# A change to a kernel

A Trainium2 kernel in raw Bass. Each change is traced through the code before it is run; then its result is given, and at the end why.

## The inputs

From the reference program:

~~~python
D_MODEL = 1024
BATCH = 1
SEQ = 256
DEPTH = 2
DEC_BATCH = 8
DEC_SEQ = 1
PAST_LEN = 256
PAGE_SIZE = 128
N_HEADS = 16
HEAD_DIM = D_MODEL // N_HEADS
MOBA_BLOCK = 256
MOBA_TOPK = 3
QUERY_CHUNK = 64
CONV_WIDTH = 31
D_FF = 2816
N_EXPERTS = 8
MOE_TOPK = 2
D_FF_EXPERT = 3584
EXPERT_GROUP = 128
N_ATTN_LAYERS = (DEPTH + 1) // 2
N_CONV_LAYERS = DEPTH // 2
LN_EPS = 1e-5
DEEPNORM_ALPHA = (2 * DEPTH) ** 0.25
DEEPNORM_BETA = (8 * DEPTH) ** -0.25
kernel_name = 'moba_conformer_moe_decoder_step'
~~~

The reference program's inputs, by name, type and shape:

~~~text
x_prompt: float32 [1, 256, 1024]
x_sample: float32 [8, 1, 1024]
cache_k: float32 [1, 20, 128, 16, 64]
cache_v: float32 [1, 20, 128, 16, 64]
state_conv: float32 [1, 8, 30, 1024]
page_table: int32 [8, 2]
c_prompt: float32 [1, 1024]
c_sample: float32 [8, 1024]
ada_w: float32 [2, 1024, 6144]
ada_b: float32 [2, 6144]
ln_g: float32 [2, 2, 1024]
ln_b: float32 [2, 2, 1024]
attn_w_qkv: float32 [1, 1024, 3072]
attn_w_o: float32 [1, 1024, 1024]
conv_w_pw1: float32 [1, 1024, 2048]
conv_b_pw1: float32 [1, 2048]
conv_w_dw: float32 [1, 31, 1024]
conv_b_dw: float32 [1, 1024]
conv_ln_g: float32 [1, 1024]
conv_ln_b: float32 [1, 1024]
conv_w_pw2: float32 [1, 1024, 1024]
conv_b_pw2: float32 [1, 1024]
ffn_w1: float32 [1, 1024, 2816]
ffn_w3: float32 [1, 1024, 2816]
ffn_w2: float32 [1, 2816, 1024]
moe_w_router: float32 [1, 1024, 8]
moe_b_router: float32 [1, 8]
moe_w1: float32 [1, 8, 1024, 3584]
moe_w3: float32 [1, 8, 1024, 3584]
moe_w2: float32 [1, 8, 3584, 1024]
~~~

## The kernel

This version passes the check below. Parts that the changes do not touch are left out, as marked.

~~~python
from contextlib import ExitStack
import concourse.bass as bass
from concourse import mybir
F32 = mybir.dt.float32
F32R = mybir.dt.float32r
I32 = mybir.dt.int32
U32 = mybir.dt.uint32
ALU = mybir.AluOpType
ACT = mybir.ActivationFunctionType
AX = mybir.AxisListType
P = 128
D = 1024
# ... lines 13 to 23 left out
NE = 8
FE = 3584
SMALL = 64
COLUMNS = 3 * NE
MAX_SMALL = NE
MAX_LARGE = 2 * T // (SMALL + 1)
LIST = MAX_SMALL + MAX_LARGE + 2
PE_TAPS = 13
DIAGS = 12
ALPHA = float(4.0 ** 0.25)
# ... lines 34 to 45 left out
CHUNKS = ((0, 2), (2, 2), (4, 2), (6, 1))
NCH = len(CHUNKS)
WBUF = 3
def expert_slots():
    slots = []
    for p in range(NCH + 1):
        if p < NCH:
# ... lines 53 to 57 left out
EXPERT_SLOTS = expert_slots()
ES = len(EXPERT_SLOTS)
LAST_W1 = [EXPERT_SLOTS.index(("w1", p, 2 * CHUNKS[p][1] - 1)) for p in range(NCH)]
LAST_W3 = [EXPERT_SLOTS.index(("w3", p, 2 * CHUNKS[p][1] - 1)) for p in range(NCH)]
TURN_AT = [n + 2 for n in LAST_W3]
TURN_HALVES = {n + b: (p, b) for p, n in enumerate(TURN_AT[:-1]) for b in range(2)}
ROWS_AT_SMALL = (ES - 7, ES - 6)
Y_AT = (2, 5)
FIRST_ROWS_AT, FIRST_COLS_AT = 4, 6
GATE_AT, GATE_ROWS_AT, NEXT_AT, GATHER_AT = 10, 24, 24, ES - 5
def build(nc, x_prompt, x_sample, cache_k, cache_v, state_conv, page_table, c_prompt, c_sample,
# ... lines 69 to 73 left out
    with ctx:
        def sb(name, shape, dt=F32, at=ctx):
            return at.enter_context(nc.sbuf_tensor(name, shape, dt))
        sems = {}
        def ev(name):
            if name not in sems:
                sems[name] = ctx.enter_context(nc.semaphore(name))
            return sems[name]
# ... lines 82 to 97 left out
        before = sb("before", [P, P])
        iota_slot = sb("iota_slot", [P, P])
        iota_e = sb("iota_e", [P, NE])
        iota_place = sb("iota_place", [P, LIST])
        column_v = sb("column_v", [P, COLUMNS])
        expert_v = sb("expert_v", [P, COLUMNS])
# ... lines 104 to 110 left out
        wr = sb("wr", [P, KC, NE])
        br = sb("br", [1, NE])
        pages_sb = sb("pages_sb", [1, NS * PAGES], I32)
# ... lines 114 to 188 left out
        moe = ExitStack()
# ... lines 190 to 199 left out
        logit = sb("logit", [P, 3, NE], at=moe)
# ... lines 201 to 203 left out
        dif = sb("dif", [P, 3], at=moe)
        edif = sb("edif", [P, 3], at=moe)
        gts = sb("gts", [P, 3, 2], at=moe)
        oh = sb("oh", [P, 2, 3, NE], at=moe)
        sel = sb("sel", [P, 3, NE], at=moe)
        rank_w = sb("rank_w", [P, 3, COLUMNS + 1], at=moe)
        gate_w = sb("gate_w", [P, 3, COLUMNS + 1], at=moe)
# ... lines 211 to 214 left out
        cnt = sb("cnt", [P, NE], at=moe)
        over = sb("over", [P, 5, NE], at=moe)
        base_s = sb("base_s", [P, NE], at=moe)
        listed = sb("listed", [P, COLUMNS], at=moe)
        scan = sb("scan", [P, 2, 2 * COLUMNS], at=moe)
        place = sb("place", [P, COLUMNS], at=moe)
        at_place = sb("at_place", [P, LIST, COLUMNS], at=moe)
        at_value = sb("at_value", [P, LIST, COLUMNS], at=moe)
# ... lines 223 to 228 stand in the diff
        h_tok_hi.append(sb("h_tok_hi2", [P, D], F32R, at=moe)[:, :])
        h_tok_lo.append(sb("h_tok_lo2", [P, D], F32R, at=moe)[:, :])
        hflat = hT[:, :, :].rearrange("p c t -> p (c t)")
        out_sb = hflat[:, 0:D]
        gsel_t = hflat[:, D:D + 384].rearrange("p (i n) -> p i n", i=3)
        gs = hflat[:, D + 384:D + 384 + T]
# ... lines 235 to 313 left out
        def wait_slot(eng, name):
            n = index[name]
            eng.wait_ge(slot_sem[n % RING], loaded[n])
        def norm_chunk(k):
            return k + 2
        psum_filled, psum_drained = ev("psum_filled"), ev("psum_drained")
        order = []
        where = {}
        block_ = ctx.enter_context(nc.Block())
        def items(eng, first, small, large):
# ... lines 324 to 337 stand in the diff
            c = slice((n % WBUF) * SLOTW, (n % WBUF + 1) * SLOTW)
            return w_hi_all[:, c], w_lo_all[:, c]
        h1_b, h3_b, out_b, t_b = (banks[:, i:i + 2, :] for i in (0, 2, 4, 6))
        x_b = banks[:, 0:4, :].rearrange("p b n -> p (b n)")
        def y_bank(k):
            return banks[:, 4 + k % 4, 0:T]
# ... lines 344 to 349 left out
        class Steps:
            def __init__(self, eng, sem):
                self.eng, self.sem, self.n, self.open = eng, sem, {}, {}
# ... lines 353 to 358 left out
            def add(self, sem, by):
                self.settle()
                self.eng.sem_inc(sem, by)
                self.n[id(sem)] = self.n.get(id(sem), 0) + by
            def reach(self, behind):
                self.eng.wait_ge(self.sem, self.n[id(self.sem)] - behind)
            def settle(self):
                for key, sem in self.open.items():
                    self.eng.wait_ge(sem, self.n[key])
                self.open = {}
            def announce(self, name):
                self.settle()
                self.eng.sem_inc(ev(name), 1)
        @block_.tensor
        def _(pe):
# ... lines 374 to 474 left out
            def norm(i, z, s, rest=(KC - 2, KC - 1), beside=(), between=None):
                for c in rest:
                    mean_chunk(i, z, c)
                first = 1 if between is None else 0
                for f in beside[:first]:
# ... lines 480 to 487 left out
                for f in beside[first:3]:
# ... lines 489 to 727 left out
            def rows_small(w, halves=range(2)):
                pe.wait_ge(ev("small_sel_ready"), w + 1)
                for b in halves:
                    for h, c0 in ((h_tok_hi, SMALL), (h_tok_lo, 0)):
                        for i, (t0, tn) in enumerate(TILES):
                            mm = pe.matmul(banks[:, b, :], sel_s[0:tn, i, c0:c0 + P], h[i][0:tn, b * 512:(b + 1) * 512],
                                           start=(c0 > 0 and i == 0), stop=(c0 == 0 and i == 2))
                    mm.then_inc(ev("small_rows_filled"), 1)
            def cols_small(w):
                pe.wait_ge(ev("small_rows_kept"), w + 1)
                for k in range(KC):
                    mm = pe.transpose(banks[:, 2 + k // 4, k % 4 * P:(k % 4 + 1) * P], out_sb[:, k * P:(k + 1) * P], ident[:, :])
                mm.then_inc(ev("small_x_filled"), 1)
# ... lines 741 to 771 left out
            def turn_small(w, p, halves=range(2)):
                pe.wait_ge(ev("moe_h3_kept"), NCH * w + p + 1)
# ... lines 774 to 778 left out
            def turn_large(w, p):
                pe.wait_ge(ev("moe_h3_kept"), NCH * w + p + 1)
# ... lines 781 to 788 left out
            def unit(w, n, x_passes, g_passes):
                kind, p, part = EXPERT_SLOTS[n]
                wide = CHUNKS[p][1]
                pe.wait_ge(ev("moe_lo_ready"), ES * w + n + 1)
                hi, lo = w_unit(n)
                if kind == "w2":
                    if part == 0:
                        pe.wait_ge(ev("moe_g_lo_ready"), NCH * w + p + 1)
                    last = 2 * wide - 1
                    for t in (2 * part, 2 * part + 1):
                        for b in range(2):
                            c = slice((t % 2) * 1024 + b * 512, (t % 2) * 1024 + (b + 1) * 512)
                            for i, (g, y) in enumerate(g_passes(p, t, hi[:, c], lo[:, c])):
                                mm = pe.matmul(out_b[:, b, :], g, y, start=(p == 0 and t == 0 and i == 0),
                                               stop=(p == NCH - 1 and t == 2 * last + 1 and i == len(g_passes(p, t, hi, lo)) - 1),
# ... lines 804 to 818 left out
                return (x, hi), (x, lo)
            def g_small(p, t, hi, lo):
                g = g_buf[:, p % 2, t * P:(t + 1) * P]
                return (g, hi), (g, lo)
            def x_large(k, hi, lo):
                return (x_m[:, 0, k, :], hi), (x_m[:, 0, k, :], lo), (x_m[:, 1, k, :], hi)
# ... lines 825 to 834 stand in the diff
                        pe.wait_ge(ev("moe_h3_kept"), NCH * w + 1 + (12, 24, 34).index(n))
                    unit(w, n, x_small, g_small)
                    if first and n == FIRST_ROWS_AT:
                        rows_large(None)
                    if first and n == FIRST_COLS_AT:
                        cols_large(None)
                    if n in Y_AT and not first:
                        y_part(w - 1, Y_AT.index(n))
                    if n == TURN_AT[0]:
                        if first:
                            pe.wait_ge(ev("large_x_ready"), 2)
                        else:
                            pe.wait_ge(ev("moe_y_added"), 4 * w)
                    if n in TURN_HALVES:
                        p, b = TURN_HALVES[n]
                        turn_small(w, p, (b,))
                    if n in ROWS_AT_SMALL:
# ... lines 852 to 858 stand in the diff
                        pe.wait_ge(ev("moe_g_lo_ready"), NCH * w + 2)
                        gate_rows(w)
                    if n == LAST_W3[2] + 1:
# ... lines 862 to 868 stand in the diff
                        pe.wait_ge(ev("large_x_ready"), 2 * d + 2)
                    if n in (8, 20, 32):
                        pe.wait_ge(ev("moe_h1_kept"), NCH * w + 1 + (8, 20, 32).index(n))
                    if n in (12, 24, 34):
                        pe.wait_ge(ev("moe_h3_kept"), NCH * w + 1 + (12, 24, 34).index(n))
                    unit(w, n, x_large, g_large)
                    if n in Y_AT:
                        y_part(w - 1, Y_AT.index(n))
                    if n in TURN_AT:
                        if n == TURN_AT[0]:
                            pe.wait_ge(ev("moe_y_added"), 4 * w)
                        turn_large(w, TURN_AT.index(n))
                    if n == GATE_ROWS_AT:
                        pe.wait_ge(ev("moe_g_lo_ready"), NCH * w + 2)
                        gate_rows(w)
                    if n == LAST_W3[2] + 1:
                        pe.wait_ge(ev("moe_gs_kept"), w + 1)
                    if n == GATHER_AT:
                        rows_large(d + 1)
                    if n == GATHER_AT + 1:
# ... lines 889 to 896 stand in the diff
            for half in range(2):
                pe.wait_ge(ev("y_ready"), half + 1)
                for i, (t0, tn) in enumerate(TILES):
                    bk = group(("y", half, i))
                    for c in range(4):
# ... lines 902 to 904 left out
        def _(act):
# ... lines 906 to 974 left out
            def exps(c):
                for hh in range(2):
                    act.wait_ge(ev("scores_ready"), 2 * c + hh + 1)
                    for i, cols in enumerate((slice(0, P), slice(P, 384))):
                        k = 2 * hh + i
                        last = act.activation(P_p[:, hh, cols], S_p[:, hh, cols], ACT.Exp, bias=st_p[:, 4 + k:5 + k],
                                              scale=0.125, accum_out=st_p[:, 8 + k:9 + k])
                        last.then_inc(ev("exps_ready"), 1)
# ... lines 983 to 1088 left out
            def cast(w, n):
                act.wait_ge(slot_sem[pos_of(n)], w * (16 * ES // RING) + moe_loaded(n))
                act.wait_ge(ev("moe_units_used"), ES * w + n + 1)
                act.copy(w_unit(n)[0], ring[:, pos_of(n), :]).then_inc(ev("moe_hi_ready"), 1)
            act.wait_ge(ev("u_stored"), 32)
            for i, (t0, tn) in enumerate(TILES):
# ... lines 1095 to 1098 left out
                if i == 0:
                    act.wait_ge(ev("top_ready"), 1)
                    act.activation(edif[:, :], dif[:, :], ACT.Exp).then_inc(ev("gate_exps_ready"), 1)
            def keep_rows_small(w):
                act.wait_ge(ev("small_rows_filled"), 2 * w + 2)
                act.copy(out_sb, flat(h1_b)).then_inc(ev("small_rows_kept"), 1)
            def keep_small(w):
                act.wait_ge(ev("small_x_filled"), w + 1)
                act.copy(x_s[:, :, :, :].rearrange("p k s n -> p (k s n)"), flat(h3_b)).then_inc(ev("small_x_ready"), 1)
# ... lines 1108 to 1113 left out
                at, _room = row_places(d)
                for n in range(2):
                    act.wait_ge(ev("large_x_filled"), (0 if d is None else 2 * d) + n + 1)
                    act.copy(x_m[:, n, :, :].rearrange("p k n -> p (k n)"), flat(at[n])).then_inc(ev("large_x_ready"), 1)
            def keep_out(w):
                act.wait_ge(ev("moe_units_used"), ES * w + WBUF + ES)
# ... lines 1120 to 1126 stand in the diff
                    if n == WBUF - 1 and not first:
                        keep_out(w - 1)
                    if first and n == FIRST_ROWS_AT + WBUF:
                        keep_rows_large(None)
                    if first and n == FIRST_COLS_AT + WBUF:
                        keep_large(None)
                    for p, (j, wide) in enumerate(CHUNKS):
                        if n == LAST_W1[p] + WBUF:
                            used(w, LAST_W1[p])
                            if not first or p:
                                act.wait_ge(ev("moe_gT_filled"), 2 * (NCH * w + p))
                            act.copy(h_rows[:, 0, 0:512 * wide], flat(h1_b)[:, 0:512 * wide]).then_inc(ev("moe_h1_kept"), 1)
                        if n == LAST_W3[p] + WBUF:
                            used(w, LAST_W3[p])
                            act.copy(h_rows[:, 1, 0:512 * wide], flat(h3_b)[:, 0:512 * wide]).then_inc(ev("moe_h3_kept"), 1)
# ... lines 1142 to 1155 stand in the diff
                    if n == WBUF - 1:
                        keep_out(w - 1)
                    for p, (j, wide) in enumerate(CHUNKS):
                        if n == LAST_W1[p] + WBUF:
                            used(w, LAST_W1[p])
                            act.wait_ge(ev("moe_gT_filled"), 2 * (NCH * w + p))
                            act.activation(h_rows[:, 0, 0:512 * wide], flat(h1_b)[:, 0:512 * wide], ACT.Silu).then_inc(ev("moe_h1_kept"), 1)
                        if n == TURN_AT[p] + WBUF:
                            act.wait_ge(ev("moe_gT_filled"), 2 * (NCH * w + p) + 2)
                            act.copy(g_buf[:, p % 2, 0:512 * wide], flat(t_b)[:, 0:512 * wide]).then_inc(ev("moe_g_hi_ready"), 1)
                            if p == NCH - 1:
                                keep_rows_large(d + 1)
                keep_large(d + 1)
            for n in range(WBUF):
# ... lines 1170 to 1177 stand in the diff
                for i, (t0, tn) in enumerate(TILES):
                    act.copy(y_rows[i][0:tn, half * 512:(half + 1) * 512], see(("y", half, i))[0:tn, :]).then_inc(ev("y_tok_ready"), 1)
        @block_.vector
        def _(dve):
            step = Steps(dve, ev("vector_step"))
            settle, announce = step.settle, step.announce
# ... lines 1184 to 1213 left out
            def split(name):
                q, n = split_no[name], index[name]
                size = stream[n][1][0][1]
                for u in range(UNITS):
# ... lines 1218 to 1220 left out
                    dve.tensor_tensor(w_lo[:, i, 0:e - o], ring[:, n % RING, o:e], w_hi[:, i, 0:e - o].bitcast(F32),
                                      ALU.subtract).then_inc(ev("w_lo_ready"), 1)
# ... lines 1223 to 1226 left out
            def low_halves(i, half):
                c = slice(4 * half, 4 * half + 4)
                dve.wait_ge(ev("h_hi_ready"), 2 * i + half + 1)
                step(dve.tensor_tensor(h_lo[:, c, :], hT[:, c, :], h_hi[:, c, :].bitcast(F32), ALU.subtract))
# ... lines 1231 to 1251 left out
            def norm_stream(n, z, stage, behind, beside):
# ... lines 1253 to 1271 left out
                for c in range(KC):
                    dve.wait_ge(hi_ready, norm_chunk(c))
                    step(dve.scalar_tensor_tensor(h_lo[:, c, 0:TP], hT[:, c, 0:TP], fuse_b[:, c, 0:1], h_hi[:, c, 0:TP].bitcast(F32),
                                                  ALU.add, ALU.subtract), lo_ready)
                    if c == 0:
                        step(dve.tensor_tensor(h_lo[:, :, TP:T], hT[:, :, TP:T], h_hi[:, :, TP:T].bitcast(F32), ALU.subtract), lo_ready)
# ... lines 1278 to 1309 left out
            def centre(i, z):
# ... lines 1311 to 1313 left out
                for part in range(PARTS):
                    c = slice(part * KC // PARTS, (part + 1) * KC // PARTS)
                    step(dve.tensor_tensor(z[:, c, :], z[:, c, :], mean.unsqueeze(1).to_broadcast([P, KC // PARTS, T]), ALU.subtract),
# ... lines 1317 to 1360 left out
            for half in range(2):
                s = slice(4 * half, 4 * half + 4)
                dve.wait_ge(ev("qkv_x_hi_ready"), 5 * half + 5)
                step(dve.tensor_tensor(h_lo[:, s, :], hT[:, s, :], h_hi[:, s, :].bitcast(F32), ALU.subtract), ev("qkv_x_lo_ready"))
# ... lines 1365 to 1419 left out
            def attend(c):
# ... lines 1421 to 1426 left out
                drained(dve.tensor_tensor(attn_lo[:, c, 0:TP], bk[:, 0:TP], attn_hi[:, c, 0:TP].bitcast(F32), ALU.subtract))
# ... lines 1428 to 1509 left out
            drained(dve.tensor_tensor(attn_lo[:, :, TP:T], bk, attn_hi[:, :, TP:T].bitcast(F32), ALU.subtract))
# ... lines 1511 to 1519 left out
            for m in range(FM):
# ... lines 1521 to 1530 left out
                if m % 2:
                    step.add(psum_drained, 4)
                    split_behind(f3)
                    for mm in (m - 1, m):
                        dve.wait_ge(ev("gm_hi_ready"), mm + 1)
                        step(dve.tensor_tensor(g_lo_f[:, mm, :], gm[:, mm % 2, :], g_hi_f[:, mm, :].bitcast(F32), ALU.subtract))
# ... lines 1537 to 1621 left out
            for p in range(4):
                c = slice(2 * p, 2 * p + 2)
                dve.wait_ge(ev("p2_x_hi_ready"), p + 1)
                step(dve.tensor_tensor(h_lo[:, c, :], hT[:, c, :], h_hi[:, c, :].bitcast(F32), ALU.subtract), ev("p2_x_lo_ready"))
# ... lines 1626 to 1642 left out
            def lower(w, n):
                dve.wait_ge(ev("moe_hi_ready"), ES * w + n + 1)
                hi, lo = w_unit(n)
                dve.tensor_tensor(lo, ring[:, pos_of(n), :], hi.bitcast(F32), ALU.subtract).then_inc(ev("moe_lo_ready"), 1)
# ... lines 1647 to 1660 left out
            step(dve.tensor_tensor(dif[:, :], top[:, :, 1], top[:, :, 0], ALU.subtract))
# ... lines 1662 to 1671 left out
            step(dve.tensor_scalar(dif[:, :], edif[:, :], 1.0, None, ALU.add))
            settle()
            step(dve.reciprocal(gts[:, :, 0], dif[:, :]))
# ... lines 1675 to 1677 left out
            for i in range(3):
                step(dve.tensor_scalar(gate_w[:, i, 0:NE], oh[:, 0, i, :], gts[:, i, 0:1], None, ALU.mult))
            settle()
            for i in range(3):
                step(dve.scalar_tensor_tensor(gate_w[:, i, 0:NE], oh[:, 1, i, :], gts[:, i, 1:2], gate_w[:, i, 0:NE],
                                              ALU.mult, ALU.add))
            settle()
            for g in range(1, 3):
                step(dve.tensor_copy(gate_w[:, :, g * NE:(g + 1) * NE], gate_w[:, :, 0:NE]))
            for i, (t0, tn) in enumerate(TILES):
                for half in range(2):
# ... lines 1689 to 1691 left out
                    drained(dve.tensor_tensor(h_tok_lo[i][0:tn, cols], bk[0:tn, :], h_tok_hi[i][0:tn, cols].bitcast(F32), ALU.subtract))
            bk = take("ranks")
            for i, (t0, tn) in enumerate(TILES):
                step(dve.scalar_tensor_tensor(rank_w[0:tn, i, 0:NE], bk[0:tn, 8 * i:8 * i + 8], 1.0, sel[0:tn, i, :],
                                              ALU.add, ALU.mult))
            settle()
            for i, (t0, tn) in enumerate(TILES):
                step(dve.tensor_scalar(rank_w[0:tn, i, 0:NE], rank_w[0:tn, i, 0:NE], -1.0, None, ALU.add))
            drained(dve.tensor_copy(cnt[:, :], bk[:, 24:32]))
            settle()
            small_step = ev("moe_small_step")
            dve.tensor_copy(rank_c[:, :], rank_w[:, :, 0]).then_inc(small_step, 1)
            dve.wait_ge(small_step, 1)
            dve.wait_ge(ev("moe_constants_ready"), 1)
            for i in range(3):
                last = dve.tensor_scalar(sel_s[:, i, :], iota_mid[:, :], rank_c[:, i:i + 1], None, ALU.is_equal)
            last.then_inc(ev("small_sel_ready"), 1)
# ... lines 1709 to 1712 left out
            step(dve.tensor_scalar(cnt[:, 0:1], cnt[:, 0:1], float(-SMALL), None, ALU.add))
            step(dve.tensor_scalar(rank_w[:, :, 0], rank_w[:, :, 0], float(-SMALL), None, ALU.add))
            settle()
            for i, least in enumerate((0, SMALL, P, P + SMALL, 2 * P)):
                step(dve.tensor_scalar(over[:, i, :], cnt[:, :], float(least), None, ALU.is_gt))
            settle()
            step(dve.tensor_tensor(listed[:, 0:NE], over[:, 0, :], over[:, 1, :], ALU.subtract))
            step(dve.tensor_tensor(base_s[:, :], over[:, 1, :], over[:, 3, :], ALU.add))
            step(dve.tensor_copy(listed[:, NE:2 * NE], over[:, 1, :]))
            step(dve.tensor_copy(listed[:, 2 * NE:3 * NE], over[:, 3, :]))
            step(dve.tensor_scalar(rank_w[:, :, 2 * NE:3 * NE], rank_w[:, :, 0:NE], float(-P), None, ALU.add))
            step(dve.tensor_copy(rank_w[:, :, NE:2 * NE], rank_w[:, :, 0:NE]))
            settle()
            step(dve.tensor_tensor(listed[:, 0:NE], listed[:, 0:NE], over[:, 2, :], ALU.add))
            step(dve.tensor_scalar(base_s[:, :], base_s[:, :], float(P), None, ALU.mult))
            settle()
            step(dve.tensor_tensor(listed[:, 0:NE], listed[:, 0:NE], over[:, 3, :], ALU.subtract))
            step(dve.tensor_tensor(rank_w[:, :, 0:NE], rank_w[:, :, 0:NE],
                                   base_s[:, :].unsqueeze(1).to_broadcast([P, 3, NE]), ALU.subtract))
            settle()
            step(dve.tensor_tensor(listed[:, 0:NE], listed[:, 0:NE], over[:, 4, :], ALU.add))
            settle()
            step(dve.tensor_copy(scan[:, 0, COLUMNS:], listed[:, :]))
            settle()
            a = 0
            while 1 << a < COLUMNS:
                step(dve.tensor_tensor(scan[:, 1 - a % 2, COLUMNS:], scan[:, a % 2, COLUMNS:],
                                       scan[:, a % 2, COLUMNS - (1 << a):2 * COLUMNS - (1 << a)], ALU.add))
# ... lines 1741 to 1749 stand in the diff
            settle()
            step(dve.tensor_scalar(place[:, :], place[:, :], -1.0, None, ALU.add))
            settle()
            step(dve.tensor_tensor(at_place[:, :, :], iota_place[:, :].unsqueeze(2).to_broadcast([P, LIST, COLUMNS]),
                                   place[:, :].unsqueeze(1).to_broadcast([P, LIST, COLUMNS]), ALU.is_equal))
            settle()
            for k, value in ((0, column_v), (1, expert_v)):
                step(dve.tensor_tensor(at_value[:, :, :], at_place[:, :, :],
                                       value[:, :].unsqueeze(1).to_broadcast([P, LIST, COLUMNS]), ALU.mult))
                settle()
                step(dve.tensor_reduce(list_f[:, k, :], at_value[:, :, :], AX.X, ALU.add))
# ... lines 1761 to 1777 stand in the diff
                    last = dve.tensor_scalar(sel_m[:, i, :], iota_slot[:, :], rank_m[:, i:i + 1], None, ALU.is_equal)
                last.then_inc(ev("large_sel_ready"), 1)
            def gated(iota, rank):
                for i in range(3):
                    last = dve.tensor_scalar(gsel_t[:, i, :], iota[:, :], rank[:, i:i + 1], gate_c[:, i:i + 1],
                                             ALU.is_equal, ALU.mult)
                last.then_inc(ev("moe_gsel_ready"), 1)
            def add_y(w, part):
                dve.wait_ge(ev("moe_y_filled"), 2 * w + part + 1)
                for b in range(2):
                    k = 4 * part + 2 * b
                    dve.tensor_tensor(zT[:, k:k + 2, :], zT[:, k:k + 2, :], banks[:, 4 + 2 * b:6 + 2 * b, 0:T], ALU.add)\
                       .then_inc(ev("moe_y_added"), 1)
# ... lines 1791 to 1797 stand in the diff
                    if not first and n in (Y_AT[0] + WBUF, Y_AT[1] + WBUF):
                        add_y(w - 1, (n - WBUF) // Y_AT[1])
                    if n == GATE_AT:
                        if first:
                            dve.tensor_copy(gate_c[:, :], gate_w[:, :, 0]).then_inc(small_step, 1)
# ... lines 1803 to 1817 stand in the diff
                            dve.wait_ge(ev("moe_gT_filled"), 2 * (NCH * w + p) + 2)
                            dve.tensor_tensor(g_cols[:, 0:256 * wide], g_cols[:, 0:256 * wide], t_b[:, 1, 0:256 * wide], ALU.mult)\
                               .then_inc(ev("moe_g_ready"), 1)
                        if n == min(TURN_AT[p] + WBUF + 2, ES - 2):
                            dve.wait_ge(ev("moe_g_hi_ready"), NCH * w + p + 1)
                            g = g_buf[:, p % 2, 0:512 * wide].rearrange("p (t s n) -> p t s n", s=2, n=SMALL)
                            dve.tensor_tensor(g[:, :, 1, :], g_cols[:, 0:256 * wide].rearrange("p (t n) -> p t n", n=SMALL),
                                              g[:, :, 0, :].bitcast(F32), ALU.subtract).then_inc(ev("moe_g_lo_ready"), 1)
            def large(d, w):
                for n in range(ES):
                    lower(w, n)
                    if n in (Y_AT[0] + WBUF, Y_AT[1] + WBUF):
# ... lines 1830 to 1836 stand in the diff
                        gated(iota_slot, rank_m)
                    if n == GATE_ROWS_AT + WBUF:
                        keep_gates(w)
# ... lines 1840 to 1846 stand in the diff
                            dve.wait_ge(ev("moe_units_used"), ES * w + WBUF + LAST_W3[p] + 1)
                            dve.wait_ge(ev("moe_h1_kept"), NCH * w + p + 1)
                            dve.tensor_tensor(rows, rows, flat(h3_b)[:, 0:512 * wide], ALU.mult).then_inc(ev("moe_h3_kept"), 1)
                        if n == min(TURN_AT[p] + WBUF + 1, ES - 2):
# ... lines 1851 to 1859 stand in the diff
            step(dve.tensor_tensor(t8[:, :, :], zT[:, :, TP:T], adaT[:, 1, 5 * KC:6 * KC, 1:9], ALU.mult))
            settle()
            for c in range(KC):
                step(dve.scalar_tensor_tensor(zT[:, c, 0:TP], zT[:, c, 0:TP], col(1, 5, c), xT[:, c, 0:TP], ALU.mult, ALU.add))
                step(dve.tensor_tensor(zT[:, c, TP:T], xT[:, c, TP:T], t8[:, c, :], ALU.add), ev("ln_chunk_ready"))
            rstd_ready(4, zT[:, :, :])
# ... lines 1866 to 1874 left out
        def _(sp):
            sp.dma_start(c_rows[0:1, :], c_prompt).then_inc(ev("c_loaded"), 16)
            sp.dma_start(c_rows[1:9, :], c_sample).then_inc(ev("c_loaded"), 16)
            def stream_loads(n):
                _name, loads, _who = stream[n]
                for at, width, kn, src, _page in loads:
                    dst = ring[:, n % RING, at:at + width].rearrange("p (k n) -> p k n", k=kn)
                    sp.dma_start(dst, src).then_inc(slot_sem[n % RING], 16)
            stream_loads(0)
            sp.dma_start(kx_tok, x_prompt[0].rearrange("(i p) d -> p i d", p=P)).then_inc(ev("x_loaded"), 16)
            sp.dma_start(kx_s[0:NS, :], x_sample[:, 0, :]).then_inc(ev("x_loaded"), 16)
            stream_loads(1)
            for dst, src in (
# ... lines 1888 to 1897 left out
                sp.dma_start(dst, src).then_inc(ev("params_loaded"), 16)
            for n in range(2, RING):
                stream_loads(n)
            sp.dma_start(pages_sb[:, :], page_table.rearrange("(o n) g -> o (n g)", o=1)).then_inc(ev("pages_loaded"), 16)
            sp.dma_start(wr[:, :, :], moe_w_router[0].rearrange("(k p) e -> p k e", p=P)).then_inc(ev("router_loaded"), 16)
            sp.dma_start(br[:, :], moe_b_router).then_inc(ev("router_loaded"), 16)
            def ring_free(n):
                if n >= RING:
                    name, _loads, who = stream[n - RING]
                    if who == "dve":
                        sp.wait_ge(ev("key_slots_used"), name[1] + 1)
                    elif who == "split":
                        sp.wait_ge(ev("w_lo_ready"), UNITS * (split_no[name] + 1))
                    else:
                        sp.wait_ge(*used[n - RING])
            phys_of = {}
            for n, (_name, loads, _who) in enumerate(stream):
# ... lines 1915 to 1917 left out
                for at, width, kn, src, page in loads:
                    if page is None:
                        dst = ring[:, n % RING, at:at + width].rearrange("p (k n) -> p k n", k=kn)
                    else:
                        seq, g = page
                        if (seq, g) not in phys_of:
                            sp.wait_ge(ev("pages_loaded"), 16)
                            i = seq * PAGES + g
                            phys_of[seq, g] = sp.value_load(pages_sb[0:1, i:i + 1], min_val=0, max_val=src.shape[0] - 1)
                        phys = phys_of[seq, g]
                        dst = ring[:, n % RING, at:at + width]
                        src = src[bass.ds(phys, 1)].rearrange("o s h d -> (o s) (h d)")
                    sp.dma_start(dst, src).then_inc(slot_sem[n % RING], 16)
            def expert_load(e, s):
                kind, p, part = EXPERT_SLOTS[s]
                j, wide = CHUNKS[p]
                if kind == "w2":
                    f0 = j * 512 + part * 256
                    src = moe_w2[0][bass.ds(e, 1), f0:f0 + 256, :].rearrange("o (k p) n -> p (o k) n", p=P)
                else:
                    w = moe_w1 if kind == "w1" else moe_w3
                    rows = SLOTW // (512 * wide) * P
                    src = w[0][bass.ds(e, 1), part * rows:(part + 1) * rows, j * 512:(j + wide) * 512].rearrange("o (k p) n -> p (o k) n", p=P)
                dst = ring[:, pos_of(s), :].rearrange("p (k n) -> p k n", n=src.shape[-1])
                sp.dma_start(dst, src).then_inc(slot_sem[pos_of(s)], 16)
            def expert(e, w, s):
                sp.wait_ge(ev("moe_lo_ready"), ES * w + s - RING + 1)
                expert_load(e, s)
            for s in range(ES):
                if s < RING:
                    ring_free(NPRE + s)
                    expert_load(0, s)
# ... lines 1950 to 1962 stand in the diff
                    sp.wait_ge(ev("y_tok_ready"), 3 * half + i + 1)
                    dst = y_prompt[0, t0:t0 + tn, cols] if i < 2 else y_sample[:, 0, cols]
                    sp.dma_start(dst, y_rows[i][0:tn, cols]).then_inc(ev("y_stored"), 16)
            sp.wait_ge(ev("y_stored"), 16 * 6)
        @block_.gpsimd
        def _(pool):
# ... lines 1969 to 1982 left out
            do(pool.iota(iota_e[:, :], pattern=[[1, NE]], base=0, channel_multiplier=0, allow_small_or_imprecise_dtypes=True))
            do(pool.iota(iota_place[:, :], pattern=[[1, LIST]], base=0, channel_multiplier=0, allow_small_or_imprecise_dtypes=True))
            do(pool.iota(column_v[:, :], pattern=[[1, COLUMNS]], base=0, channel_multiplier=0, allow_small_or_imprecise_dtypes=True))
            do(pool.iota(expert_v[:, :], pattern=[[0, 3], [1, NE]], base=0, channel_multiplier=0, allow_small_or_imprecise_dtypes=True))
# ... lines 1987 to 2064 left out
~~~

## The check

Each version is built for the chip and then run in the instruction-level simulator with its race detector on. The run must end, and the outputs must be finite and agree with the reference within bounds. A version can fail by a data race, a semaphore race, a deadlock, NaN or inf, wrong values, a read of memory that it has not written, or a refusal by the build. The simulator fills memory that was never written with NaN and refuses most reads of bytes that still belong to an earlier tile. The race detector takes semaphore waits and drains, with what follows from them, as order. Queue order serves between TensorE's matmuls and transposes, except in the row-tile case below; on another engine it does not order a compute instruction's write after an earlier compute instruction's read, whatever the distance. It also counts as data races, when nothing orders them, two engines on one PSUM bank and 32-partition quadrant, reads included; two matmuls from different row tiles of one tiling mode into one bank and quadrant; and two Pool instructions in which different Q7 cores both read or both write the same 16 partitions, the cores being counted from each operand's start partition. A wait on an engine's compute instruction covers its earlier compute instructions. Most reads of SBUF or PSUM bytes last written under another tensor's name are refused, padding included.

## Change 1, to the kernel above

~~~diff
--- before.py
+++ after.py
@@ -223,6 +223,7 @@
         n_items = sb("n_items", [P, 4], I32, at=moe)
         column_of = sb("column_of", [P, LIST], I32, at=moe)
         expert_of = sb("expert_of", [P, LIST], I32, at=moe)
+        turn_of = sb("turn_of", [P, 2, LIST], I32, at=moe)
         list_f = sb("list_f", [P, 2, LIST], at=moe)
         h_tok_hi = [h_hi[:, :, :].rearrange("p c t -> p (c t)")[:, i * D:(i + 1) * D] for i in range(2)]
         h_tok_lo = [h_lo[:, :, :].rearrange("p c t -> p (c t)")[:, i * D:(i + 1) * D] for i in range(2)]
@@ -324,14 +325,13 @@
             first()
             eng.wait_ge(ev("moe_list_ready"), 1)
             n_small = eng.value_load(n_items[0:1, 0:1], min_val=0, max_val=MAX_SMALL)
-            with eng.Fori(0, MAX_SMALL) as d:
+            n_large = eng.value_load(n_items[0:1, 1:2], min_val=0, max_val=MAX_LARGE)
+            with eng.Fori(0, max(MAX_SMALL, MAX_LARGE)) as d:
+                with eng.If(n_large > d):
+                    large(d, eng.value_load(turn_of[0:1, 0, bass.ds(d, 1)], min_val=1, max_val=LIST))
+                eng.nop()
                 with eng.If(n_small > d):
-                    small(d)
-                eng.nop()
-            n_large = eng.value_load(n_items[0:1, 1:2], min_val=0, max_val=MAX_LARGE)
-            with eng.Fori(0, MAX_LARGE) as d:
-                with eng.If(n_large > d):
-                    large(d, eng.value_load(n_items[0:1, 0:1], min_val=0, max_val=MAX_SMALL))
+                    small(d + 1, eng.value_load(turn_of[0:1, 1, bass.ds(d, 1)], min_val=1, max_val=LIST))
                 eng.nop()
             return eng.value_load(n_items[0:1, 3:4], min_val=0, max_val=LIST)
         def w_unit(n):
@@ -825,10 +825,10 @@
             def g_large(p, t, hi, lo):
                 g, g_low = g_buf[:, p % 2, t * P:(t + 1) * P], g_buf[:, p % 2, 1024 + t * P:1024 + (t + 1) * P]
                 return (g, hi), (g, lo), (g_low, hi)
-            def small(w, first=False):
+            def small(q, w, first=False):
                 for n in range(ES):
                     if n == 0:
-                        pe.wait_ge(ev("small_x_ready"), w + 1)
+                        pe.wait_ge(ev("small_x_ready"), q + 1)
                     if n in (8, 20, 32):
                         pe.wait_ge(ev("moe_h1_kept"), NCH * w + 1 + (8, 20, 32).index(n))
                     if n in (12, 24, 34):
@@ -852,7 +852,7 @@
                         b = ROWS_AT_SMALL.index(n)
                         if b == 0:
                             pe.wait_ge(ev("moe_h1_kept"), NCH * (w + 1))
-                        rows_small(w + 1, (b,))
+                        rows_small(q + 1, (b,))
                     if n == TURN_AT[-1]:
                         turn_small(w, NCH - 1)
                     if n == GATE_ROWS_AT:
@@ -862,7 +862,7 @@
                         pe.wait_ge(ev("moe_gs_kept"), w + 1)
                     if n == GATHER_AT + 1:
                         pe.wait_ge(ev("moe_h3_kept"), NCH * (w + 1))
-                        cols_small(w + 1)
+                        cols_small(q + 1)
             def large(d, w):
                 for n in range(ES):
                     if n == 0:
@@ -889,8 +889,7 @@
                         cols_large(d + 1)
             rows_small(0)
             cols_small(0)
-            last = items(pe, lambda: small(0, first=True), lambda d: small(d + 1),
-                         lambda d, n_small: large(d, n_small + d + 1))
+            last = items(pe, lambda: small(0, 0, first=True), small, large)
             y_part(last, 0)
             y_part(last, 1)
             norm(4, zT, hT, range(KC))
@@ -1120,7 +1119,7 @@
                 act.copy(out_sb, flat(out_b)).then_inc(ev("moe_out_kept"), 1)
             def used(w, n):
                 act.wait_ge(ev("moe_units_used"), ES * w + WBUF + n + 1)
-            def small(w, first=False):
+            def small(q, w, first=False):
                 for n in range(ES):
                     if not first or n >= WBUF:
                         cast(w, n)
@@ -1142,14 +1141,14 @@
                         if n == TURN_AT[p] + WBUF:
                             act.wait_ge(ev("moe_gT_filled"), 2 * (NCH * w + p) + 1)
                             if p == NCH - 1:
-                                keep_rows_small(w + 1)
+                                keep_rows_small(q + 1)
                             act.activation(g_cols[:, 0:256 * wide], t_b[:, 0, 0:256 * wide], ACT.Silu).then_inc(ev("moe_silu_ready"), 1)
                         if n == min(TURN_AT[p] + WBUF + 2, ES - 2):
                             act.wait_ge(ev("moe_g_ready"), NCH * w + p + 1)
                             g = g_buf[:, p % 2, 0:512 * wide].rearrange("p (t s n) -> p t s n", s=2, n=SMALL)
                             act.copy(g[:, :, 0, :], g_cols[:, 0:256 * wide].rearrange("p (t n) -> p t n", n=SMALL))\
                                .then_inc(ev("moe_g_hi_ready"), 1)
-                keep_small(w + 1)
+                keep_small(q + 1)
             def large(d, w):
                 for n in range(ES):
                     cast(w, n)
@@ -1170,8 +1169,7 @@
                 cast(0, n)
             keep_rows_small(0)
             keep_small(0)
-            last = items(act, lambda: small(0, first=True), lambda d: small(d + 1),
-                         lambda d, n_small: large(d, n_small + d + 1))
+            last = items(act, lambda: small(0, 0, first=True), small, large)
             keep_out(last)
             norm(4, zT[:, :, :], hT[:, :, :])
             for half in range(2):
@@ -1741,9 +1739,10 @@
                 settle()
                 a += 1
             total = scan[:, a % 2, COLUMNS:]
-            n_all, n_small = total[:, COLUMNS - 1:COLUMNS], total[:, NE - 1:NE]
+            n_all, n_small, n_large = total[:, COLUMNS - 1:COLUMNS], total[:, NE - 1:NE], dif[:, 0:1]
             step(dve.tensor_copy(n_items[:, 0:1], n_small))
             step(dve.tensor_tensor(n_items[:, 1:2], n_all, n_small, ALU.subtract))
+            step(dve.tensor_tensor(n_large, n_all, n_small, ALU.subtract))
             step(dve.tensor_scalar(n_items[:, 2:3], n_all, 1.0, None, ALU.add))
             step(dve.tensor_copy(n_items[:, 3:4], n_all))
             step(dve.tensor_tensor(place[:, :], total, listed[:, :], ALU.mult))
@@ -1761,17 +1760,26 @@
                 settle()
             step(dve.tensor_copy(column_of[:, :], list_f[:, 0, :]))
             step(dve.tensor_copy(expert_of[:, :], list_f[:, 1, :]))
+            settle()
+            for k, count in ((0, n_small), (1, n_large)):
+                step(dve.tensor_scalar(list_f[:, k, :], iota_place[:, :], float(k), count, ALU.add, ALU.min))
+            settle()
+            for k in range(2):
+                step(dve.scalar_tensor_tensor(turn_of[:, k, :], list_f[:, k, :], 1.0, iota_place[:, :], ALU.add, ALU.add))
             announce("moe_list_ready")
-            def select_small(w):
-                dve.wait_ge(ev("small_rows_filled"), 2 * w)
-                c = dve.value_load(column_of[0:1, bass.ds(w - 1, 1)], min_val=0, max_val=COLUMNS - 1)
+            def select_small(q):
+                dve.wait_ge(ev("small_rows_filled"), 2 * q)
+                c = dve.value_load(column_of[0:1, bass.ds(q - 1, 1)], min_val=0, max_val=COLUMNS - 1)
                 dve.tensor_copy(rank_c[:, :], rank_w[:, :, bass.ds(c, 1)].rearrange("p i o -> p (i o)")).then_inc(small_step, 1)
-                dve.wait_ge(small_step, 2 * w + 1)
+                dve.wait_ge(small_step, 2 * q + 1)
                 for i in range(3):
                     last = dve.tensor_scalar(sel_s[:, i, :], iota_mid[:, :], rank_c[:, i:i + 1], None, ALU.is_equal)
                 last.then_inc(ev("small_sel_ready"), 1)
-            def select_large(d, w):
-                c = dve.value_load(column_of[0:1, bass.ds(w - 1, 1)], min_val=0, max_val=COLUMNS - 1)
+            def large_column(d):
+                return dve.value_load(column_of[0:1, bass.ds(d + dve.value_load(n_items[0:1, 0:1], min_val=0, max_val=MAX_SMALL), 1)],
+                                      min_val=0, max_val=COLUMNS - 1)
+            def select_large(d):
+                c = large_column(d)
                 dve.tensor_copy(rank_m[:, :], rank_w[:, :, bass.ds(c, 1)].rearrange("p i o -> p (i o)")).then_inc(ev("moe_large_step"), 1)
                 dve.wait_ge(ev("moe_large_step"), 2 * d + 1)
                 for i in range(3):
@@ -1791,7 +1799,7 @@
             def keep_gates(w):
                 dve.wait_ge(ev("moe_gs_filled"), w + 1)
                 dve.tensor_copy(gs, banks[:, 7, 0:T]).then_inc(ev("moe_gs_kept"), 1)
-            def small(w, first=False):
+            def small(q, w, first=False):
                 for n in range(ES):
                     if not first or n >= WBUF:
                         lower(w, n)
@@ -1803,15 +1811,15 @@
                             dve.wait_ge(small_step, 2)
                         else:
                             dve.wait_ge(ev("moe_gs_filled"), w)
-                            c = dve.value_load(column_of[0:1, bass.ds(w - 1, 1)], min_val=0, max_val=COLUMNS - 1)
+                            c = dve.value_load(column_of[0:1, bass.ds(q - 1, 1)], min_val=0, max_val=COLUMNS - 1)
                             dve.tensor_copy(gate_c[:, :], gate_w[:, :, bass.ds(c, 1)].rearrange("p i o -> p (i o)")).then_inc(small_step, 1)
-                            dve.wait_ge(small_step, 2 * w + 2)
+                            dve.wait_ge(small_step, 2 * q + 2)
                         gated(iota_twice, rank_c)
                     if n == GATE_ROWS_AT + WBUF:
                         keep_gates(w)
                     if n == NEXT_AT:
                         dve.wait_ge(ev("moe_gsel_ready"), w + 1)
-                        select_small(w + 1)
+                        select_small(q + 1)
                     for p, (j, wide) in enumerate(CHUNKS):
                         if n == min(TURN_AT[p] + WBUF + 1, ES - 2):
                             dve.wait_ge(ev("moe_silu_ready"), NCH * w + p + 1)
@@ -1830,7 +1838,7 @@
                         add_y(w - 1, (n - WBUF) // Y_AT[1])
                     if n == GATE_AT:
                         dve.wait_ge(ev("moe_gs_filled"), w)
-                        c = dve.value_load(column_of[0:1, bass.ds(w - 1, 1)], min_val=0, max_val=COLUMNS - 1)
+                        c = large_column(d)
                         dve.tensor_copy(gate_c[:, :], gate_w[:, :, bass.ds(c, 1)].rearrange("p i o -> p (i o)"))\
                            .then_inc(ev("moe_large_step"), 1)
                         dve.wait_ge(ev("moe_large_step"), 2 * d + 2)
@@ -1840,7 +1848,7 @@
                     if n == NEXT_AT:
                         dve.wait_ge(ev("moe_gsel_ready"), w + 1)
                         dve.wait_ge(ev("large_rows_filled"), 2 * d + 2)
-                        select_large(d + 1, w + 1)
+                        select_large(d + 1)
                     for p, (j, wide) in enumerate(CHUNKS):
                         rows = h_rows[:, 0, 0:512 * wide]
                         if n == LAST_W3[p] + WBUF:
@@ -1851,9 +1859,8 @@
                             dve.wait_ge(ev("moe_g_hi_ready"), NCH * w + p + 1)
                             dve.tensor_tensor(g_buf[:, p % 2, 1024:1024 + 512 * wide], flat(t_b)[:, 0:512 * wide],
                                               g_buf[:, p % 2, 0:512 * wide].bitcast(F32), ALU.subtract).then_inc(ev("moe_g_lo_ready"), 1)
-            select_large(0, dve.value_load(n_items[0:1, 0:1], min_val=0, max_val=MAX_SMALL) + 1)
-            last = items(dve, lambda: small(0, first=True), lambda d: small(d + 1),
-                         lambda d, n_small: large(d, n_small + d + 1))
+            select_large(0)
+            last = items(dve, lambda: small(0, 0, first=True), small, large)
             add_y(last, 0)
             add_y(last, 1)
             dve.drain()
@@ -1950,13 +1957,16 @@
                 else:
                     expert(0, 0, s)
             sp.wait_ge(ev("moe_list_ready"), 1)
-            n_more = sp.value_load(n_items[0:1, 3:4], min_val=0, max_val=LIST)
-            with sp.Fori(0, LIST - 1) as i:
-                with sp.If(n_more > i):
-                    e = sp.value_load(expert_of[0:1, bass.ds(i, 1)], min_val=0, max_val=NE - 1)
-                    for s in range(ES):
-                        expert(e, i + 1, s)
-                sp.nop()
+            n_small = sp.value_load(n_items[0:1, 0:1], min_val=0, max_val=MAX_SMALL)
+            n_large = sp.value_load(n_items[0:1, 1:2], min_val=0, max_val=MAX_LARGE)
+            with sp.Fori(0, max(MAX_SMALL, MAX_LARGE)) as d:
+                for k, count, at in ((0, n_large, n_small + d), (1, n_small, d)):
+                    with sp.If(count > d):
+                        e = sp.value_load(expert_of[0:1, bass.ds(at, 1)], min_val=0, max_val=NE - 1)
+                        w = sp.value_load(turn_of[0:1, k, bass.ds(d, 1)], min_val=1, max_val=LIST)
+                        for s in range(ES):
+                            expert(e, w, s)
+                    sp.nop()
             for half in range(2):
                 cols = slice(half * 512, (half + 1) * 512)
                 for i, (t0, tn) in enumerate(TILES):
~~~

### Trace

1. The diff, hunk by hunk.
- Allocation: new I32 `turn_of` [P, 2, LIST]. With T = 264 (256 prompt plus 8 sample tokens), MAX_LARGE = 528 // 65 = 8, LIST = 18, so 144 bytes per partition.
- `items`: one loop of 8 trips, `large(d, turn_of[0,d])` then `small(d+1, turn_of[1,d])`.
- PE, ACT and DVE `small(q, w)`: q counts small items, w counts all items. `small_x_ready`, `rows_small`, `cols_small`, `keep_rows_small`, `keep_small`, `select_small` and `small_step` move to q. Apart from `moe_small_step` (that is `small_step`) and `moe_large_step`, which stays on d, every per-item `moe_*` count stays on w.
- DVE list building: `n_large` is written into `dif[:, 0:1]`, `list_f` is reused, and `turn_of` is written.
- `large_column(d)` reads `column_of[d + n_small]`; `select_large` loses w.
- SP: the same interleaved order, expert from `expert_of[at]`, w from `turn_of`.

2. Are the turn values right? `list_f[k,d] = min(d + k, count)` and `turn_of = list_f + 1 + d`. So turn_of[0,d] = min(d, n_small) + 1 + d and turn_of[1,d] = min(d+1, n_large) + 1 + d.
- n_small=2, n_large=3: large0 w=1, small(1) w=2, large1 w=3, small(2) w=4, large2 w=2+1+2=5.
- n_small=3, n_large=1: large0 w=1, small(1) w=2, small(2) w=1+1+1=3, small(3) w=4.
- Both sequences are consecutive and end at n_all, which `items` returns from `n_items[3]`.
- The largest value loaded is at most 16, inside `max_val=LIST`.

3. Is the new list code ordered and legal? The `n_large` write into `dif` follows the `reciprocal` read of `dif`, with several `settle()` calls between them. The ACT read of `dif` comes before `edif` exists, and DVE consumes `edif` earlier. The new `settle()` separates the copies out of `list_f` from its overwrite, the second `settle()` separates that write from its read, and `announce` settles before it raises `moe_list_ready`. The scalars are one immediate and one F32 [P,1] pointer. The I32 output from fp32 values has the same form as the `n_items` writes. All operands start at partition 0. `turn_of` is fully written before any engine passes `moe_list_ready`.

4. Are the indices in bounds? `select_large(d+1)` reads index d+1+n_small, at most 8+8=16 < 18. SP reads `n_small + d`, at most 15. `select_small(q+1)` reads index q, at most 8. Smalls occupy places 0..n_small-1 and larges follow, as in the old `w - 1`.

5. Do the q-counters agree?
- `small_step` is 1 before the loop, 2 at the first GATE_AT, and `select_small(1)` waits for 3. Item q waits for 2q+2 and `select_small(q+1)` for 2q+3. Only smalls increment it.
- `small_sel_ready`, `small_rows_filled` (2 per item), `small_rows_kept`, `small_x_filled` and `small_x_ready` each advance per small item, and every changed wait uses q.
- The large-only counters stay on d.

6. Is any small-only semaphore still counted by w? The `moe_*` semaphores are checked against both bodies:
- `moe_h1_kept`: ACT increments it in small (`act.copy(h_rows[:, 0 ...`) and in large (Silu into `h_rows`).
- `moe_h3_kept`: ACT increments it in small, DVE in large.
- `moe_g_hi_ready` and `moe_g_lo_ready`: both bodies.
- `moe_gsel_ready`, `moe_gs_kept` and `moe_y_added`: both bodies.
- `moe_g_ready`: incremented only by `dve.tensor_tensor(g_cols..., t_b[:, 1 ...], ALU.mult).then_inc(ev("moe_g_ready"), 1)` in DVE `small`. The printed DVE `large` increments `moe_large_step`, `moe_h3_kept` and `moe_g_lo_ready` and not this one.
- `moe_silu_ready`: incremented only by `act.activation(g_cols..., ACT.Silu).then_inc(ev("moe_silu_ready"), 1)` in ACT `small`. ACT `large`, printed in full, increments `moe_h1_kept` and `moe_g_hi_ready` only.

The two waits on these are context lines, left unchanged:
`dve.wait_ge(ev("moe_silu_ready"), NCH * w + p + 1)` and `act.wait_ge(ev("moe_g_ready"), NCH * w + p + 1)`.
In the old order all smalls ran first, so w equalled the small count. That is no longer so.

7. The counts, run by hand with NCH = 4, n_large ≥ 1 and n_small ≥ 1.
- small(0,0): `moe_silu_ready` reaches 4, and the DVE waits for 1..4 are met. `moe_g_ready` reaches 4.
- large(0, w=1): neither semaphore moves.
- small(q=1, w=2), p=0: ACT performs the Silu and `moe_silu_ready` becomes 5. DVE waits for 4·2+0+1 = 9.
- ACT then reaches `TURN_AT[0] + WBUF + 2` and waits for `moe_g_ready` ≥ 9, which stands at 4. Only the blocked DVE can raise it.
- ACT cannot issue another Silu and DVE cannot multiply. PE stops at `moe_g_lo_ready` or `moe_lo_ready`, and SP stops at `moe_lo_ready`. Nothing can advance on any schedule.

8. Do the inputs reach that case? There are 528 assignments over 8 experts, mean 66, against SMALL = 64.
- Expert 0 has `cnt - SMALL` left after the first item. A remainder of 1..64 lists a small. An expert with 1..64 tokens lists a small, and one with 129..192 tokens lists a large and a small.
- An expert among 1..7 with 65..128 tokens lists a large.
- n_large = 0 needs the seven others at 64 or fewer, with expert 0 holding 80..128.
- n_small = 0 needs expert 0 at 64 or fewer and all the others in 65..128, apart from empty experts and much larger counts.
- Both are narrow cases. The routing counts are not printed, but a mix is by far the likely one.

9. Can a race come earlier, in large(0) directly after small(0), or at the entry of small(1)? A small-to-large transition existed already. What is new is large-to-small, up to p=0.
- PE enters with `small_x_ready` ≥ 2, raised at the end of ACT small(0). `x_s` is a buffer of its own and is read only by smalls.
- PE's first writes to `h1_b` and `h3_b` follow `rows_large` and `cols_large(d+1)`. Their banks come from `row_places`, which is left out. PE small does not wait on `large_x_ready` at n=0. If `at[n]` overlaps `h1_b`, the read by `keep_large(d + 1)` still precedes ACT's `cast(w, 0)`, and `unit` waits on `moe_lo_ready`, which follows `moe_hi_ready` of that cast. A wait on that instruction covers ACT's earlier ones.
- `out_sb` holds the small rows until `cols_small(1)`. `keep_out` waits on `moe_units_used` of later units, so it comes after that.
- ACT's `h_rows` write waits on `moe_gT_filled`, which is counted by w. DVE's multiply on those rows precedes `turn_large` through `moe_h3_kept`.
- `gate_c` is rewritten after `moe_gs_filled` ≥ w.
- ACT's Silu writes `g_cols`. Its last reader raised `moe_g_lo_ready`, which PE awaited before the turn that ACT waits for.
- ACT reads `t_b[:, 0]`, bank 6, after the large's DVE read of `t_b`. That read reaches ACT through `moe_g_lo_ready`, PE's w2 units and `moe_gT_filled`.
The printed lines order each of these.

10. Weighing. The mismatch of steps 6 and 7 stops the run on every schedule once a small follows a large, and step 8 makes that order very probable. A build refusal of the nested `value_load` or of register pressure is not shown by any printed line. An earlier race through the omitted bank placement is possible but is ordered by the chain in step 9. The forecast is a deadlock at `dve.wait_ge(ev("moe_silu_ready"), NCH * w + p + 1)` in the first small item after a large one, waiting for 9 with the count stuck at 5.

Verdict before the run: it deadlocks (chance of passing: 4 in 100).

### Result

The version deadlocked.

~~~text
DeadlockException: Deadlock detected!
simulate(): machine quiescent with 22 timeline(s) still parked — deadlock:
  Core 0: ACT waits for DVE, DVE waits for ACT.
  The program has branches, so an instruction said to be still to come may never run.
  Core 0: ACT is stuck at I-8102 (TensorCopy, kernel.py:1149): moe_g_read
~~~

## Why change 1 failed

Another version passed the same check. Against the failing version (the hunks that bear on the fault; 5 others are left out):

~~~diff
--- before.py
+++ after.py
@@ -1144,7 +1144,7 @@
                                 keep_rows_small(q + 1)
                             act.activation(g_cols[:, 0:256 * wide], t_b[:, 0, 0:256 * wide], ACT.Silu).then_inc(ev("moe_silu_ready"), 1)
                         if n == min(TURN_AT[p] + WBUF + 2, ES - 2):
-                            act.wait_ge(ev("moe_g_ready"), NCH * w + p + 1)
+                            act.wait_ge(ev("moe_g_ready"), NCH * q + p + 1)
                             g = g_buf[:, p % 2, 0:512 * wide].rearrange("p (t s n) -> p t s n", s=2, n=SMALL)
                             act.copy(g[:, :, 0, :], g_cols[:, 0:256 * wide].rearrange("p (t n) -> p t n", n=SMALL))\
                                .then_inc(ev("moe_g_hi_ready"), 1)
@@ -1822,7 +1821,7 @@
                         select_small(q + 1)
                     for p, (j, wide) in enumerate(CHUNKS):
                         if n == min(TURN_AT[p] + WBUF + 1, ES - 2):
-                            dve.wait_ge(ev("moe_silu_ready"), NCH * w + p + 1)
+                            dve.wait_ge(ev("moe_silu_ready"), NCH * q + p + 1)
                             dve.wait_ge(ev("moe_gT_filled"), 2 * (NCH * w + p) + 2)
                             dve.tensor_tensor(g_cols[:, 0:256 * wide], g_cols[:, 0:256 * wide], t_b[:, 1, 0:256 * wide], ALU.mult)\
                                .then_inc(ev("moe_g_ready"), 1)
~~~

The rule comes from the code: a wait count must be measured in the items that raise the semaphore. `moe_silu_ready` and `moe_g_ready` are raised only in `small`, NCH = 4 times per item. The change left `act.wait_ge(ev("moe_g_ready"), NCH * w + p + 1)` and `dve.wait_ge(ev("moe_silu_ready"), NCH * w + p + 1)` on w. The passing kernel was protected by running all smalls first, so w equalled the small count.

Now `large(0)` takes w = 1 and the next small has q = 1, w = 2. At p = 0 ACT's Silu brings `moe_silu_ready` to 5, and DVE waits for 4·2+1 = 9. ACT's copy into `g[:, :, 0, :]` waits for `moe_g_ready` 9, which stands at 4, and only DVE's blocked multiply raises it. That is the message's cycle, with ACT stuck at I-8102, a TensorCopy on `moe_g_read`. The message shows no counts; they come from the code.

The repair changes both waits to `NCH * q + p + 1`, which is 5 here. That matches the increments, so it removes this fault. The passing version also differs in five hunks that are left out, so the run does not show that these two lines alone pass. Changing one wait alone would still block (not run). A chip would hang too (not run): the Trainium skill, "Debugging Trainium Hangs", names unsatisfiable semaphore waits as a cause of hangs.

The trace in hindsight. Step 6 decided it, by finding two small-only semaphores still counted by w; step 7's 9 against 5 and 4 recounts correctly. One false phrase, in step 6: ACT `large` "increments `moe_h1_kept` and `moe_g_hi_ready` only". Through `cast`, `keep_out`, `keep_rows_large` and `keep_large` it also raises `moe_hi_ready`, `moe_out_kept`, `large_rows_kept` and `large_x_ready`; none is `moe_silu_ready`, so the finding stands.

Step 1 inferred T = 264, step 8 guessed the routing mix, and steps 3 and 9 leaned on left-out lines (`dif` readers, `row_places`). The result does not show T or the left-out lines, but it shows this much: the build accepted the nested `value_load`, the inputs do put a small after a large, and no race was reported before the deadlock.

To carry over. When a change interleaves two kinds of loop item and splits one counter into a per-kind count and an overall count, list for every semaphore which bodies increment it. Then check each wait on it, the unchanged context lines included, against the matching counter.
